# A change to a kernel

A Trainium2 kernel in Tile. Each change is traced through the code before it is run; then its result is given, and at the end why.

## The inputs

From the reference program:

~~~python
D_MODEL = 1024
BATCH = 1
SEQ = 512
DEPTH = 1
GRID_W = 64
CTX_LEN = 256
CHUNK = 128
RET_HEADS = 4
RET_DK = 128
RET_DV = 128
ML_HEADS = 4
ML_DH = 128
RET_W = RET_HEADS * RET_DK
RET_VW = RET_HEADS * RET_DV
ML_W = ML_HEADS * ML_DH
N_ML_GATES = 4 * ML_HEADS
FFN_HIDDEN = -((-8 * D_MODEL) // (3 * 256)) * 256
ROPE_BASE = 10000.0
EPS = 1e-6
IN_WIDTHS = (RET_W, RET_W, RET_VW, RET_VW, ML_W, ML_W, ML_W, ML_W, N_ML_GATES, D_MODEL, D_MODEL)
IN_COLS = sum(IN_WIDTHS)
DEPTH_2 = 4
N_MIXERS = 3
N_A = (DEPTH_2 + 2) // 3
N_B = (DEPTH_2 + 1) // 3
N_C = DEPTH_2 // 3
NORM_EPS = 1e-6
Q_BLOCK = 128
NEG_INF = -1e30
MOD_GAIN = 0.5
A_HEADS = 8
A_Q_RANK = 512
A_KV_RANK = 256
A_NOPE = 128
A_ROPE = 64
A_VDIM = 128
A_WIDTH = A_HEADS * A_VDIM
A_IN = A_Q_RANK + A_KV_RANK + A_ROPE + A_WIDTH
B_HEADS = 16
B_KV_HEADS = 4
B_GROUP = B_HEADS // B_KV_HEADS
B_HDIM = 64
B_WINDOW = 128
B_BLOCK = 128
B_WIDTH = B_HEADS * B_HDIM
B_KVW = B_KV_HEADS * B_HDIM
C_WIDTH = D_MODEL
def setup_inputs(seed=0):
    out = dict(first_inputs(seed))
    for name, value in second_inputs(seed + 1).items():
        if name != "x":
            out[name + "_2"] = value
    return out
def setup_inputs(seed=0):
    import zlib
    import numpy as np
    out = dict(_drawn_inputs(seed))
    spreads = {}
    factors = {'norm1_gain': 5.105,
     'norm2_gain': 8.0,
     'g_pre_2': 7.23,
     'g_post_2': 8.0,
     'a_g_q_2': 8.0,
     'a_g_kv_2': 8.0,
     'b_sink_2': 8.0,
     'c_conv_b_2': 5.258,
     'c_f_freq_2': 8.0}
    for name, (base, spread) in spreads.items():
        noise = np.random.default_rng([zlib.crc32(name.encode()), seed]).standard_normal(out[name].shape)
        drawn = base * np.exp(spread * noise) if base else spread * noise
        out[name] = __import__('jax').numpy.asarray(drawn.astype(out[name].dtype))
    for name, factor in factors.items():
        out[name] = (out[name] * factor).astype(out[name].dtype)
    return out
~~~

## The kernel

This version passes the check below. Parts that the changes do not touch are left out, as marked.

~~~python
import math
from contextlib import ExitStack
from itertools import islice
import numpy as np
import concourse.bass as bass
import concourse.tile as tile
from concourse import mybir
F32 = mybir.dt.float32
F32R = mybir.dt.float32r
AF = mybir.ActivationFunctionType
ALU = mybir.AluOpType
AX = mybir.AxisListType
PSUM = bass.MemoryType.PSUM
DRAM = bass.MemoryType.DRAM
D = 1024
N = 512
NC = 256
KT = D // 128
FFN = 2816
# ... lines 20 to 39 left out
    cols = (t % 64).astype(np.float32)
    out = []
    for width, dup in ((128, 1), (64, 2)):
# ... lines 43 to 51 left out
def host_constants():
    p = np.arange(128)[:, None]
    ident = np.eye(128, dtype=np.float32)
    rc, rs, ac, as_ = _rope_tables()
# ... lines 56 to 64 left out
    first = {"rc": rc, "rs": rs, "tpos": np.ascontiguousarray(tpos), "dist": dist}
    second = {"ac": ac, "as": as_}
    return {"parts": parts, "first": first, "second": second}
def conv_constants():
# ... lines 69 to 102 left out
    lo, hi = math.log(1e-2) / 1.5, math.log(1e-2) / 0.3
# ... lines 104 to 106 left out
def pack(parts):
    off, cols, o = {}, [], 0
# ... lines 109 to 117 left out
def mix(*items):
    live = [[g, n, 0] for g, n in items if g is not None]
    while live:
        x = min(live, key=lambda x: x[2] / x[1])
        try:
            next(x[0])
        except StopIteration:
            live.remove(x)
            continue
        x[2] += 1
        yield
def weave(*items):
    for _ in mix(*items):
        pass
def chain(*gens):
    for g in gens:
        yield from g
LATE = "g_pre_2"
class HL:
    def __init__(self, hi, lo):
        self.hi, self.lo = hi, lo
    def __getitem__(self, key):
# ... lines 140 to 148 stand in the diff
        self.late.append(sq)
# ... lines 150 to 174 stand in the diff
    def __init__(self, tc, I, coff, dbg=None):
        self.tc, self.nc, self.I, self.coff = tc, tc.nc, I, coff
        self.dbg = dbg or {}
        self.st = ExitStack()
    def pool(self, name, bufs=1, space=None, st=None):
        kw = {"space": space} if space is not None else {}
        return (st or self.st).enter_context(self.tc.tile_pool(name=name, bufs=bufs, **kw))
    def dump(self, name, ap):
        if name in self.dbg:
            for k, t in enumerate(ap):
                self.nc.sync.dma_start(self.dbg[name][:, k, :], t)
    def setup(self):
        nc, I = self.nc, self.I
# ... lines 188 to 194 left out
        self.bp = self.pool("big", BIG)
        self.sp = self.pool("small", 4)
# ... lines 197 to 199 left out
        self.xd = self.dp.tile([KT, 128, N], F32, name="xd")
        self.cd = self.dp.tile([KT, 128, NC], F32, name="cd")
        self.gd = [self.dp.tile([KT, 128, n], F32, name="gd" + str(n)) for n in (N, NC)]
        self.od = [self.dp.tile([KT, 128, n], F32, name="od" + str(n)) for n in (N, NC)]
# ... lines 204 to 209 left out
        self.ident = self.c["ident"]
        self.ones1 = self.cp.tile([128, 1], F32, name="ones1")
# ... lines 212 to 214 left out
        self.eps = self.cp.tile([128, 1], F32, name="eps")
# ... lines 216 to 262 left out
    def col(self, name, r0, n=1):
        o = self.po[name] + r0
        return self.pc[:, o:o + n]
    def mm(self):
        return self.pp.tile([128, 512], F32, tag="mm", name="mm")
    def mm2(self):
        return self.p2.tile([128, 1024], F32, tag="mm2", name="mm2")
    def t(self, n=512, dt=F32):
# ... lines 271 to 283 stand in the diff
        if n == 512:
            return [self.b() for _ in range(kt)]
        out = []
        for k in range(0, kt, 2):
            p = self.b()
            out += [p[:, 0:256], p[:, 256:512]]
        return out[:kt]
    def split(self, dst, src):
        self.nc.scalar.copy(dst.hi, src)
        self.nc.vector.tensor_tensor(dst.lo, src, dst.hi.bitcast(F32), ALU.subtract)
    def wload(self, W, r0, kt, c0, n):
        raw = self.wr.tile([128, 1024], F32, tag="raw", name="raw")[:, :kt * n].rearrange("p (k c) -> p k c", k=kt)
        self.nc.sync.dma_start(raw, W[r0:r0 + 128 * kt, c0:c0 + n].rearrange("(k p) c -> p k c", p=128))
        return raw
    def wslot(self, kt, n):
        h, l = (self.wh.tile([128, 1024], F32R, tag=x, name=x)[:, :kt * n].rearrange("p (k c) -> p k c", k=kt)
                for x in ("whi", "wlo"))
        return HL(h, l)
    def wm(self, W, r0, kt, c0, n=128):
# ... lines 303 to 314 stand in the diff
        nc = self.nc
        n = len(pairs)
        for i, (l, r) in enumerate(pairs):
            nc.tensor.matmul(ps, l.hi, r.hi, start=start and i == 0, stop=False)
            nc.tensor.matmul(ps, l.hi, r.lo, start=False, stop=False)
            nc.tensor.matmul(ps, l.lo, r.hi, start=False, stop=stop and i == n - 1)
    def proj(self, w, act, n, c0=0, m=128):
        ps = self.mm()[:m, :n]
        self.mac(ps, [(x[:, c0:c0 + m], a) for x, a in zip(w, act)])
# ... lines 324 to 329 stand in the diff
        tm = []
        for j in range(nt):
            a, b = self.b(), self.b()
            for h, t in enumerate((a, b)):
                nc.sync.dma_start(t, src[128 * j:128 * j + 128, 512 * h:512 * h + 512])
            tm.append((a, b))
        yield
        for k in range(KT):
            ps = self.mm()
            for j in range(nt):
                nc.tensor.transpose(ps[:, 128 * j:128 * j + 128], tm[j][k // 4][:, 128 * (k % 4):128 * (k % 4) + 128], self.ident)
            (nc.scalar.copy if k % 2 else nc.vector.tensor_copy)(dst[k], ps[:, :n])
            yield
    def mod(self, W, w0, cond, bias, dst_x, dst_c):
        nc = self.nc
        acc = self.ap.tile([128, 256], F32, tag="acc", name="acc")
        for k2 in range(0, KT, 2):
            ps = self.mm()[:, :256]
            for k in (k2, k2 + 1):
                raw = self.wload(W, 128 * k, 1, w0, 1024)
# ... lines 350 to 366 left out
    def mod_stream(self):
# ... lines 368 to 374 left out
        for l in range(4):
            v = [self.c2.tile([128, 2, 8], F32, name=f"mod{l}{i}") for i in range(5)]
            self.mo[l] = (v[3], v[0], v[4])
            for i in range(3):
# ... lines 379 to 381 left out
                for j in range(2 if both else 1):
                    if i == 1:
                        nc.vector.scalar_tensor_tensor(v[3][:, j, :], v[1][:, j, :], 1.0, self.col("g_pre_2", 8 * l, 8), ALU.add, ALU.mult)
                    if i == 2:
                        nc.vector.tensor_tensor(v[4][:, j, :], v[2][:, j, :], self.col("g_post_2", 8 * l, 8), ALU.mult)
                self.have.add(6 + 3 * l + i)
                yield
    def mods(self, n):
        return islice(self.stream, n), n
    def need(self, i):
# ... lines 392 to 398 stand in the diff
    def rstd1(self, x):
        r = Rms(self, N, DH, 1, None)
        r.add(x)
        return r
    def apply(self, x, bc, n, G, S, dst, kt):
        nc = self.nc
        for k in range(kt):
            t = self.t(n)
            nc.vector.scalar_tensor_tensor(t, x[k], G[:, k:k + 1], bc, ALU.mult, ALU.mult)
            d = dst[k]
            if S is None:
                self.split(d, t)
            else:
                nc.scalar.activation(d.hi, t, AF.Identity, bias=S[:, k:k + 1])
                nc.vector.scalar_tensor_tensor(d.lo, t, S[:, k:k + 1], d.hi.bitcast(F32), ALU.add, ALU.subtract)
            yield
    def norm_apply(self, *a):
        for _ in self.apply(*a):
            pass
    def hl(self, pool, shape, tag):
        return HL(pool.tile(shape, F32R, tag=tag + "h", name=tag + "h"), pool.tile(shape, F32R, tag=tag + "l", name=tag + "l"))
# ... lines 420 to 423 left out
        nc.scalar.activation(a, a, AF.Exp, scale=-1.0)
# ... lines 425 to 434 left out
    def first_block(self):
        nc, I = self.nc, self.I
        st = ExitStack()
        c1 = mp = self.pool("c1", 1, st=st)
        C, X = self.actf(KT, NC), self.actf(KT, N)
        first = self.rows(False, nc.sync)
# ... lines 441 to 447 left out
        late = self.rows(True, nc.gpsimd)
# ... lines 449 to 455 left out
        def spill():
# ... lines 457 to 460 left out
        mv = self.mv
# ... lines 462 to 481 left out
        W = I["w_in"][0]
# ... lines 483 to 583 left out
            nc.vector.scalar_tensor_tensor(sw, sw, scale, cf["rs"], ALU.mult, ALU.mult)
# ... lines 585 to 660 left out
                    nc.vector.tensor_tensor(sw, sw, cf["rs"], ALU.mult)
# ... lines 662 to 687 left out
        def ret_chain(pair):
            o = out[pair, False]
            for u in range(2):
# ... lines 691 to 708 left out
                S = yield from scores(o.K[u], o.q[u])
# ... lines 710 to 737 left out
        def ml_chain(pair):
            o = out[pair, True]
            for u in range(2):
                h = 2 * pair + u
                S = yield from scores(o.K[u], o.q[u])
                zs = []
                for d in range(2):
# ... lines 745 to 763 left out
                    for n, i in enumerate(range(4) if d == 0 else range(3, -1, -1)):
                        bias = cw[:, 2 + i, r:r + 1]
                        dd = self.t()
                        sl = slice(128 * i, 128 * i + 128)
                        nc.scalar.activation(dd[:, sl], dg[:, sl], AF.Exp, bias=bias)
                        w = slice(128 * i, N) if d == 0 else slice(0, 128 * i + 128)
                        rest = slice(128 * i + 128, N) if d == 0 else slice(0, 128 * i)
# ... lines 771 to 773 left out
                        P = HL(self.t(dt=F32R), self.t(dt=F32R))[:, w]
# ... lines 775 to 812 left out
        merged = self.acts(KT, N)
        def merge():
            for k in range(KT):
                if k >= nbg:
                    yield from bgate(k)
                a, b = sg.pop((k, 4112)), sg.pop((k, 5136))
                for t, nm, y in ((a, "w_ret_up", yret), (b, "w_ml_up", yml)):
                    nc.vector.tensor_tensor(t, self.proj(self.wm(I[nm][0], 0, 4, 128 * k), y, N), t, ALU.mult)
                    yield
                nc.vector.tensor_tensor(a, a, b, ALU.add)
                self.split(merged[k], a)
        weave((merge(), 22), self.mods(4))
# ... lines 825 to 869 stand in the diff
        nc.gpsimd.dma_start(self.sink, I["b_sink_2"].rearrange("a h -> (a h)").partition_broadcast(128))
        self.swm = self.c2.tile([128, 384], F32R, name="swm")
        zz = self.t(384)
        nc.vector.memset(zz, 0.0)
# ... lines 874 to 880 stand in the diff
        self.cs = {}
# ... lines 882 to 964 stand in the diff
            self.nc.scalar.copy(sw[a:a + 32, :], ps[a + 32:a + 64, :])
            self.nc.scalar.copy(sw[a + 32:a + 64, :], ps[a:a + 32, :])
# ... lines 967 to 982 left out
        ps = self.mm()
# ... lines 984 to 986 left out
    def softmax(self, S, P, rd, scale, sink=None):
# ... lines 988 to 994 left out
        nc.scalar.activation(P, S, AF.Exp, bias=s[:, 1:2], scale=scale, accum_out=s[:, 2:3])
# ... lines 996 to 999 left out
    def transposed(self, blocks):
        ps = self.mm()
        for i, b in enumerate(blocks):
            self.nc.tensor.transpose(ps[:, 128 * i:128 * i + 128], b, self.ident)
        n = 128 * len(blocks)
        d = HL(self.t(n, F32R), self.t(n, F32R))
        self.split(d, ps[:, :n])
# ... lines 1007 to 1020 stand in the diff
            if len(late) > lag:
                second()
                yield
        while late:
            second()
            yield
    def mla(self, j, ctx_out, bg):
        nc, I = self.nc, self.I
        W, Wq, Wkv = I["a_w_in_2"][j], I["a_w_q_2"][j], I["a_w_kv_2"][j]
        scale = 192 ** -0.5
        ns = (N, NC)
        kv32 = [self.actf(2, N), self.actf(2, NC)]
        q32 = [None, None]
        qn = [None, None]
        kvn = [self.acts(2, N), self.acts(2, NC)]
# ... lines 1036 to 1048 stand in the diff
                    nc.scalar.copy(q32[i][c], ps)
                    rq[i].add(q32[i][c])
                    if c == 3:
                        qn[i] = self.acts(4, n)
                        self.norm_apply(q32[i], rq[i].rstd(), n, self.col("a_g_q_2", 4 * j, 4), None, qn[i], 4)
                elif c < 6:
                    nc.scalar.copy(kv32[i][c - 4], ps)
                    rkv[i].add(kv32[i][c - 4])
                    if c == 5:
                        self.norm_apply(kv32[i], rkv[i].rstd(), n, self.col("a_g_kv_2", 2 * j, 2), None, kvn[i], 2)
                elif c == 6:
                    self.split(kr[i], self.rope64(ps) if i == 0 else ps)
                else:
                    t = self.t(n)
                    nc.scalar.activation(t, ps, AF.Silu)
# ... lines 1064 to 1072 stand in the diff
                return [t[:, k, :] for k in range(KT)]
            return f
        order = [4, 5, 6] + list(range(7, 15)) + [0, 1, 2, 3]
        weave((self.stream_tiles([(load(c), use(c, 0), use(c, 1) if ctx_out or c in (4, 5, 6) else None) for c in order], WB - 2), 30), bg)
        H = {}
        def prep(hp):
            vp = self.wslot(2, 256)
            for u in range(2):
                raw = self.wload(Wkv, 0, 2, 512 * hp + 256 * u, 256)
# ... lines 1082 to 1091 left out
            V = []
            for i, t0 in ((1, 0), (0, 0), (0, 2)):
                ps = self.mm()
                for u in range(2):
                    self.proj_t(kvn[i], 128 * (t0 + u), vp, ps[:, 256 * u:256 * u + 256])
                d = self.bhl()
                self.split(d, ps)
                V += [d[:, 0:256], d[:, 256:512]]
                yield
# ... lines 1101 to 1109 stand in the diff
                t = self.wslot(4, 128)
                self.split(rp[:, :, 64 * u:64 * u + 64], raw[:, :, 128:192])
                self.split(t, raw[:, :, 0:128])
                o = H[2 * hp + u]
                o.update(q=[], qs=[x[u] if x else None for x in qs])
                for i, n in ((0, N), (1, NC))[:2 if ctx_out else 1]:
                    q = self.bhl(n)
# ... lines 1117 to 1119 left out
            rp = [rp[:, k, :] for k in range(4)]
# ... lines 1121 to 1124 left out
        def stageA(h, i):
            o = H[h]
            n = (N, NC)[i]
            o["P", i], o["rd", i] = [], self.sp.tile([128, 4], F32, tag="rd", name="rd")
            for qt in range(n // 128):
                sl = slice(128 * qt, 128 * qt + 128)
# ... lines 1131 to 1135 left out
                    nc.tensor.matmul(dst, o["qs"][i][:, sl], kr[x].hi, start=False, stop=False)
                    nc.tensor.matmul(dst, o["qs"][i][:, sl], kr[x].lo, start=False, stop=True)
                tot = 768 if i == 0 else 256
                P = self.P(tot)
# ... lines 1140 to 1162 left out
        for h in range(8):
            two = ctx_out
# ... lines 1165 to 1171 left out
    def swa(self, bg):
        nc, I = self.nc, self.I
        W = I["b_w_in_2"][0]
        scale = 64 ** -0.5
        ns = (N, NC)
# ... lines 1177 to 1179 left out
        V, ks, gq, gs = [], {}, {}, {}
        def vproj():
            wv = self.wv(W, 1280)
            for i, t0 in ((0, 0), (0, 2), (1, 0)):
                ps = self.mm()
                for u in range(2):
                    self.proj_t(self.h[i], 128 * (t0 + u), wv, ps[:, 256 * u:256 * u + 256])
                d = self.bhl()
                self.split(d, ps)
# ... lines 1189 to 1197 stand in the diff
                    r = self.t(n)
                    nc.scalar.copy(r, ps)
                for v in range(2):
                    a, b = slice(64 * v, 64 * v + 64), slice(64 - 64 * v, 128 - 64 * v)
                    hi, lo = ks[i, g + v] = self.bhl(n).both()
                    nc.scalar.copy(hi[a, :], r[a, :])
                    nc.vector.tensor_tensor(lo[a, :], r[a, :], hi[a, :].bitcast(F32), ALU.subtract)
                    nc.scalar.copy(hi[b, :], hi[a, :].bitcast(F32))
# ... lines 1206 to 1233 stand in the diff
                                          for u in range(2)], 0)
        U = {}
        def stageA(g, i, qt):
            sl = slice(128 * qt, 128 * qt + 128)
# ... lines 1238 to 1241 left out
            for v in range(4):
# ... lines 1243 to 1252 left out
                P = self.P(nb + 256)
# ... lines 1254 to 1258 left out
        def stageB(g, i, qt):
            Ps, rd, blocks, sl = U.pop((g, i, qt))
# ... lines 1261 to 1292 left out
    def filter_setup(self):
        nc, I = self.nc, self.I
# ... lines 1295 to 1323 left out
        for z, n in zip(zs, (N, NC)):
            ps = self.mm()
            nc.tensor.matmul(ps[0:64, :n], w1, z, start=True, stop=True)
            h = sine(ps[0:64, :n], n, sm[:, 3:4])
            yield
# ... lines 1329 to 1335 stand in the diff
            yield
    def filters(self):
        ahead = None
        for x in ((0, 0), (0, 1), (1, 0), (1, 1), None):
            head = self.filter_head(*x) if x else None
# ... lines 1341 to 1343 left out
            ahead = x and (*x, *head)
    def filter_head(self, cg, o):
        nc, I = self.nc, self.I
# ... lines 1347 to 1349 left out
        nc.sync.dma_start(wb, W3[:, 2048 + 1024 * o + 512 * cg:2048 + 1024 * o + 512 * cg + 512])
        dl = self.b()
# ... lines 1352 to 1358 stand in the diff
            nc.vector.tensor_tensor(l[0:64, :], t, w[0:64, :].bitcast(F32), ALU.subtract)
            nc.scalar.copy(w[64:128, :], w[0:64, :].bitcast(F32))
            ws.append((w, l[0:64, :]))
        return dl, ws
    def filter_unit(self, cg, o, dl, ws):
        nc, I = self.nc, self.I
        for i, nt in ((0, 2), (1, 1)):
# ... lines 1366 to 1410 left out
    def hyena(self, bg):
        nc, I = self.nc, self.I
        W = I["c_w_in_2"][0]
        ns = (N, NC)
        F, G = [], []
        def tables():
# ... lines 1417 to 1421 left out
            for lst, nm in ((F, "k_dftc"), (G, "k_idftc")):
                a = self.b()
                nc.sync.dma_start(a, I[nm])
                lst.append(a)
        def table(lst, i, s, kt, m, w):
            if i == 0:
                return lst[s][:, 256 * kt + m:256 * kt + m + w]
            return lst[4][:, 128 * s + m:128 * s + m + w]
# ... lines 1430 to 1439 stand in the diff
                    nc.scalar.activation(t, ps, AF.Silu)
                    g = U[c, i, 2][u]
                    nc.vector.tensor_tensor(g, g, t, ALU.mult)
                    return
                d = U[c, i, q][u]
                nc.scalar.activation(d, ps, AF.Identity, scale=self.col("c_conv_w_2", 24 + r), bias=self.col("c_conv_b_2", r))
                nc.vector.scalar_tensor_tensor(d[:, 1:n], ps[:, 0:n - 1], self.col("c_conv_w_2", r), d[:, 1:n], ALU.mult, ALU.add)
# ... lines 1447 to 1453 stand in the diff
            half, nt = n // 2, n // 256
            z = U.pop((c, i, 0))
            for o in range(2):
                gx = U.pop((c, i, 1 + o))
# ... lines 1458 to 1476 left out
                for jt in range(nt):
                    kk = self.wr.tile([128, 1024], F32, tag="raw", name="raw")
                    nc.sync.dma_start(kk, self.ks[i][o, jt, c])
                    ps2 = self.mm2()
                    for par in range(2):
# ... lines 1482 to 1487 left out
                        m1, m2, y = self.t(), self.t(), self.P(512)
# ... lines 1489 to 1497 left out
                for u in range(2):
# ... lines 1499 to 1511 left out
                    if o:
                        nc.sync.dma_start(self.od[i][2 * c + u], gx[u])
                    yield
                z = gx
        weave((dense(0, WB - 2), 16))
        tables()
# ... lines 1518 to 1538 stand in the diff
            elif l == 1:
# ... lines 1540 to 1564 stand in the diff
    from concourse.bass_utils import run_bass_kernel_spmd
    nc = bacc.Bacc("TRN2", target_bir_lowering=False, num_devices=1)
    arrays = {n: np.ascontiguousarray(v) for n, v in inputs.items()}
    coff = {}
    for n, p in host_constants().items():
# ... lines 1570 to 1573 left out
    I = {n[3:-5]: nc.dram_tensor(n, v.shape, mybir.dt.from_np(v.dtype), kind="ExternalInput").ap() for n, v in arrays.items()}
# ... lines 1575 to 1579 left out
~~~

## The check

Each version is built for the chip and then run in the instruction-level simulator with its race detector on. The run must end, and the outputs must be finite and agree with the reference within bounds. A version can fail by a data race, a semaphore race, a deadlock, NaN or inf, wrong values, a read of memory that it has not written, or a refusal by the build. The simulator fills memory that was never written with NaN and refuses most reads of bytes that still belong to an earlier tile. Tile gives a tile its slot at its first write; tiles of one tag take their slots in the order in which the code first writes them, while other ready work may be reordered; a deadlock over slots is found when the kernel is built.

## Change 1, to the kernel above

~~~diff
--- before.py
+++ after.py
@@ -140,9 +140,16 @@
         return HL(self.hi[key], self.lo[key])
     def both(self):
         return self.hi, self.lo
+class Bank:
+    def __init__(self, ps):
+        self.ps, self.o = ps, 0
+    def take(self, n):
+        self.o += n
+        return self.ps[:, self.o - n:self.o]
 class Rms:
-    def __init__(self, k, n, width, count, ps):
-        self.k, self.n, self.width, self.count, self.ps, self.i, self.late = k, n, width, count, ps, 0, []
+    def __init__(self, k, n, width, count, bank):
+        self.k, self.n, self.width, self.count, self.i, self.late = k, n, width, count, 0, []
+        self.cols = bank and bank.take(count * n // 128)
     def add(self, x):
         sq = self.k.t(self.n)
         self.k.nc.scalar.activation(sq, x, AF.Square)
@@ -150,25 +157,22 @@
         while len(self.late) > RL:
             self.sum(self.late.pop(0))
     def sum(self, sq):
-        nc, n = self.k.nc, self.n
+        for j in range(self.n // 128):
+            c = self.count * j + self.i
+            self.k.nc.tensor.matmul(self.cols[:, c:c + 1], sq[:, 128 * j:128 * j + 128], self.k.ones1, start=True, stop=True)
         self.i += 1
-        for j in range(n // 128):
-            def add(start=False):
-                return nc.tensor.matmul(self.ps[:, j:j + 1], sq[:, 128 * j:128 * j + 128], self.k.ones1, start=start,
-                                        stop=self.i == self.count and j == n // 128 - 1)
-            if self.i == 1 and j == 0:
-                self.first = add(True)
-            else:
-                with self.k.tc.issue_after(self.first.ins):
-                    add()
     def rstd(self):
         nc, nt = self.k.nc, self.n // 128
-        if self.ps is None:
-            self.ps = self.k.mm()
+        if self.cols is None:
+            self.cols = Bank(self.k.mm()).take(self.count * nt)
         while self.late:
             self.sum(self.late.pop(0))
-        s = self.k.sp.tile([128, 8], F32, tag="rs", name="rs")
-        nc.scalar.activation(s[:, :nt], self.ps[:, :nt], AF.Sqrt, bias=self.k.eps, scale=1.0 / self.width)
+        s = self.k.sp.tile([128, 12], F32, tag="rs", name="rs")
+        v = self.cols
+        if self.count > 1:
+            v = s[:, 8:8 + nt]
+            nc.vector.tensor_reduce(v, self.cols.rearrange("p (j i) -> p j i", i=self.count), AX.X, ALU.add)
+        nc.scalar.activation(s[:, :nt], v, AF.Sqrt, bias=self.k.eps, scale=1.0 / self.width)
         nc.vector.reciprocal(s[:, 4:4 + nt], s[:, :nt])
         return self.k.over_columns([s[:, 4 + j:5 + j] for j in range(nt)], 128)
 class Kern:
@@ -271,13 +275,13 @@
         return self.tp.tile([128, 512], dt, tag="t", name="t")[:, :n]
     def P(self, n=512, dt=F32):
         return self.Pp.tile([128, 768], dt, tag="P", name="P")[:, :n]
-    def b(self, dt=F32):
-        return self.bp.tile([128, 512], dt, tag="b", name="b")
+    def b(self, n=512, dt=F32):
+        return self.bp.tile([128, 512], dt, tag="b", name="b")[:, :n]
     def bhl(self, n=512):
         if n <= 256:
-            t = self.b(F32R)
+            t = self.b(dt=F32R)
             return HL(t[:, 0:n], t[:, 256:256 + n])
-        return HL(self.b(F32R)[:, :n], self.b(F32R)[:, :n])
+        return HL(self.b(dt=F32R)[:, :n], self.b(dt=F32R)[:, :n])
     def acts(self, kt, n):
         return [self.bhl(n) for _ in range(kt)]
     def actf(self, kt, n):
@@ -303,12 +307,19 @@
         t = self.wslot(kt, n)
         self.split(t, self.wload(W, r0, kt, c0, n))
         return [t[:, k, :] for k in range(kt)]
-    def wheld(self, W, c0, slot):
-        hi, lo = ([slot(dt=F32R)[:, 0:512].rearrange("p (k c) -> p k c", k=4) for _ in range(2)] for _ in range(2))
-        raw = self.wload(W, 0, KT, c0, 128)
-        for i in range(2):
-            self.split(HL(hi[i], lo[i]), raw[:, 4 * i:4 * i + 4, :])
-        return [HL(hi[k // 4][:, k % 4, :], lo[k // 4][:, k % 4, :]) for k in range(KT)]
+    def wheld(self, W, c0, slot, r0=0, kt=KT):
+        if slot is None:
+            return self.wm(W, r0, kt, c0)
+        per = 6 if kt == 6 and slot == self.P else 4
+        raw = self.wload(W, r0, kt, c0, 128)
+        out = []
+        for k in range(0, kt, per):
+            n = min(per, kt - k)
+            hi, lo = (slot(128 * n, F32R) for _ in range(2))
+            t = HL(hi.rearrange("p (k c) -> p k c", k=n), lo.rearrange("p (k c) -> p k c", k=n))
+            self.split(t, raw[:, k:k + n, :])
+            out += [t[:, x, :] for x in range(n)]
+        return out
     def wv(self, W, c0):
         return self.wm(W, 0, 4, c0, 256) + self.wm(W, 512, 4, c0, 256)
     def mac(self, ps, pairs, start=True, stop=True):
@@ -324,6 +335,20 @@
         return ps
     def proj_t(self, act, t0, w, ps):
         self.mac(ps, [(a[:, t0:t0 + 128], x) for x, a in zip(w, act)])
+    def lead(self, loads, h, first=None):
+        b2 = self.mm2()
+        banks = [b2[:, 0:512], b2[:, 512:1024], self.mm()]
+        ws = [f(x) for f, x in zip(loads, (self.P, self.P, None))]
+        if first:
+            yield from first(ws)
+        for w, ps in zip(ws, banks):
+            self.mac(ps[:, 0:256], [(x, a[:, 0:256]) for x, a in zip(w, h)])
+            yield
+        for k in range(KT):
+            for w, ps in zip(ws, banks):
+                self.mac(ps[:, 256:512], [(w[k], h[k][:, 256:512])], k == 0, k == KT - 1)
+            yield
+        return ws, banks
     def load_T(self, src, n, dst):
         nc = self.nc
         nt = n // 128
@@ -392,7 +417,7 @@
         while i not in self.have:
             next(self.stream)
     def rstd(self, xs, n, width):
-        r = Rms(self, n, width, len(xs), self.mm())
+        r = Rms(self, n, width, len(xs), Bank(self.mm()))
         for x in xs:
             r.add(x)
         return r.rstd()
@@ -825,45 +850,84 @@
         X = self.actf(KT, N)
         for k in range(KT):
             nc.sync.dma_start(X[k], self.xd[k])
-        def wout():
-            for k in range(KT):
-                ps = self.proj(self.wm(I["w_out"][0], 0, KT, 128 * k), merged, N)
-                nc.vector.scalar_tensor_tensor(X[k], ps, mv[2][:, 0, k:k + 1], X[k], ALU.mult, ALU.add)
-                rs.add(X[k])
-                yield
-        rs = Rms(self, N, D, KT, self.mm2())
-        weave((wout(), 8), self.mods(2))
-        self.dump("xmix", X)
+        halves = [slice(0, 256), slice(256, 512)]
+        def passes(W, r0, kt, act, gate, slots, rs):
+            ws = [None] * KT
+            for g, sl in enumerate(halves):
+                for k in range(KT) if g == 0 else (5, 6, 7, 3, 4, 0, 1, 2):
+                    if g == 0:
+                        ws[k] = self.wheld(W, 128 * k, slots[k], r0, kt)
+                    ps = self.proj(ws[k], [a[:, sl] for a in act], 256)
+                    nc.vector.scalar_tensor_tensor(X[k][:, sl], ps, gate[:, 0, k:k + 1], X[k][:, sl], ALU.mult, ALU.add)
+                    rs[g].add(X[k][:, sl])
+                    yield
+        def norm2(g):
+            sl = halves[g]
+            yield from self.apply([x[:, sl] for x in X], rs[g].rstd(), 256, G2, mv[3][:, 0, :], [x[:, sl] for x in h2], KT)
+        def sums(width):
+            b2 = self.mm2()
+            return [Rms(self, 256, width, KT, Bank(b2[:, 512 * g:512 * g + 512])) for g in range(2)]
+        self.need(4)
         G2 = c1.tile([128, 8], F32, name="G2")
         nc.vector.scalar_tensor_tensor(G2, mv[4][:, 0, :], 1.0, self.col("norm2_gain", 0, 8), ALU.add, ALU.mult)
         h2 = self.acts(KT, N)
-        weave((self.apply(X, rs.rstd(), N, G2, mv[3][:, 0, :], h2, KT), 8))
+        rs = sums(D)
+        b, P = self.b, self.P
+        out = passes(I["w_out"][0], 0, KT, merged, mv[2], [b, b, b, P, P, None, None, None], rs)
+        weave((islice(out, KT), KT), self.mods(2))
+        weave((out, KT), (norm2(0), KT))
         Wi, Wo = I["w_ffn_in"][0], I["w_ffn_out"][0]
+        def weights(j, s):
+            return lambda slot=None: self.wheld(Wi, FFN * s + 128 * j, slot)
+        early = {}
+        def head():
+            todo = [(0, 0), (0, 1), (1, 0)]
+            ws, banks = yield from self.lead([weights(*x) for x in todo], h2)
+            early.update(zip(todo, banks))
+        weave((norm2(1), 8), (head(), 11))
+        def hidden(j0, nj):
+            hid = self.acts(nj, N)
+            for j in range(j0, j0 + nj):
+                gs = self.t()
+                ps = [early.pop((j, x)) if (j, x) in early else self.proj(weights(j, x)(), h2, N) for x in range(2)]
+                nc.scalar.activation(gs, ps[0], AF.Silu)
+                nc.vector.tensor_tensor(gs, ps[1], gs, ALU.mult)
+                self.split(hid[j - j0], gs)
+                yield
+            return hid
         def ffn():
-            for g, (j0, nj) in enumerate(((0, 8), (8, 8), (16, 6))):
-                hid = self.acts(nj, N)
-                for j in range(j0, j0 + nj):
-                    gs = self.t()
-                    nc.scalar.activation(gs, self.proj(self.wm(Wi, 0, KT, 128 * j), h2, N), AF.Silu)
-                    nc.vector.tensor_tensor(gs, self.proj(self.wm(Wi, 0, KT, FFN + 128 * j), h2, N), gs, ALU.mult)
-                    self.split(hid[j - j0], gs)
+            for j0 in (0, 8):
+                hid = yield from hidden(j0, 8)
+                for k in range(KT):
+                    ps = self.proj(self.wm(Wo, 128 * j0, 8, 128 * k), hid, N)
+                    nc.vector.scalar_tensor_tensor(X[k], ps, mv[5][:, 0, k:k + 1], X[k], ALU.mult, ALU.add)
                     yield
-                for k in range(KT):
-                    ps = self.proj(self.wm(Wo, 128 * j0, nj, 128 * k), hid, N)
-                    nc.vector.scalar_tensor_tensor(X[k], ps, mv[5][:, 0, k:k + 1], X[k], ALU.mult, ALU.add)
-                    if g == 2:
-                        rs.add(X[k])
-                    yield
-        rs = Rms(self, N, D, KT, self.mm2())
-        weave((ffn(), 46), self.mods(14))
-        bc = rs.rstd()
-        rs = Rms(self, N, D, KT, self.mm2())
-        for k in range(KT):
-            nc.vector.scalar_tensor_tensor(X[k], X[k], self.col("final_gain", k), bc, ALU.mult, ALU.mult)
-            rs.add(X[k])
-        self.dump("x1", X)
+        weave((ffn(), 32), self.mods(14))
+        self.need(7)
+        last = hidden(16, 6)
+        hid = []
+        def collect():
+            hid.extend((yield from last))
+        weave((collect(), 6), (self.context(), 17))
+        rs = sums(D)
+        r2 = sums(D)
+        self.h[0] = self.acts(KT, N)
+        m = self.mo[0]
+        def norm3(g):
+            sl = halves[g]
+            x = [t[:, sl] for t in X]
+            bc = rs[g].rstd()
+            for k in range(KT):
+                nc.vector.scalar_tensor_tensor(x[k], x[k], self.col("final_gain", k), bc, ALU.mult, ALU.mult)
+                r2[g].add(x[k])
+                nc.sync.dma_start(self.xd[k][:, sl], x[k])
+                yield
+            yield from self.apply(x, r2[g].rstd(), 256, m[0][:, 0, :], m[1][:, 0, :], [t[:, sl] for t in self.h[0]], KT)
+        out = passes(Wo, 2048, 6, hid, mv[5], [b, P, P, P, P, None, None, None], rs)
+        weave((islice(out, KT), KT))
+        weave((out, KT), (norm3(0), 16))
         st.close()
-        return X, rs
+        self.pending = norm3(1)
     def second_setup(self):
         nc, I = self.nc, self.I
         self.sink = self.c2.tile([128, 16], F32, name="sink")
@@ -874,7 +938,7 @@
         nc.vector.tensor_copy(zz[:, 0:128], self.c["mcaus"])
         nc.vector.tensor_copy(zz[:, 256:384], self.c["mrev"])
         nc.vector.tensor_copy(self.swm, zz)
-        self.mo, self.have = {}, set()
+        self.mo, self.have, self.h = {}, set(), {}
         self.mv = [self.c2.tile([128, 2, 8], F32, name=f"mv{i}") for i in range(6)]
         self.stream = self.mod_stream()
     def axial(self):
@@ -882,83 +946,86 @@
         for k, (o, n) in self.coff["second"].items():
             self.cs[k] = self.b()
             self.nc.sync.dma_start(self.cs[k], self.I["k_second"][:, o:o + n])
-    def pre(self, m, X, rs, j, n, spill, out):
-        h = out[j] = self.acts(KT, n)
-        g = self.apply(X, rs.rstd(), n, m[0][:, j, :], m[1][:, j, :], h, KT)
-        for k in range(KT):
-            if spill is not None:
-                self.nc.sync.dma_start(spill[k], X[k])
-            next(g)
-            yield
-    def post(self, m, y, rs, X, rs2, j, n):
-        nc = self.nc
-        bc = rs.rstd()
-        for k in range(KT):
-            t = self.t(n)
-            nc.vector.scalar_tensor_tensor(t, y[k], m[2][:, j, k:k + 1], bc, ALU.mult, ALU.mult)
-            nc.vector.tensor_tensor(X[k], X[k], t, ALU.add)
-            if rs2 is not None:
-                rs2.add(X[k])
-            yield
-    def lagged(self, nk, two, lag):
-        out = [(0, k) for k in range(nk)]
-        if two:
-            for k in range(nk):
-                out.insert(min(2 * k + lag, len(out)), (1, k))
-        return out
-    def layer_end(self, l, W, two):
+    def layer_end(self, l, W):
         nc = self.nc
         m = self.mo[l]
-        ns = (N, NC)[:1 + two]
-        acts, ys, X, rs = [], [], [], []
-        rp = self.mm2()
-        for i, n in enumerate(ns):
-            a = self.acts(KT, n)
+        groups = ([(1, 0)] if l < 3 else []) + [(0, 0), (0, 256)]
+        b2 = self.mm2()
+        banks = [Bank(b2[:, 512 * z:512 * z + 512]) for z in range(2)]
+        h = {0: self.acts(KT, N), 1: self.acts(KT, NC)} if l < 3 else None
+        slots = [self.b] * 3 + [self.P] * 2 + [None] * 3
+        ws = {}
+        class Group:
+            pass
+        def product(z):
+            o = Group()
+            i, t0 = groups[z]
+            acts = []
+            for k in range(0, KT, 2):
+                t = self.t()
+                nc.sync.dma_start(t.rearrange("p (k c) -> p k c", k=2), self.od[i][k:k + 2, :, t0:t0 + 256].rearrange("k p c -> p k c"))
+                a = self.bhl()
+                self.split(a, t)
+                acts += [a[:, 0:256], a[:, 256:512]]
+            o.y = [self.b() for _ in range(KT // 2)]
+            o.rs = Rms(self, 256, D, KT, banks[z % 2])
+            for k in (5, 6, 7, 3, 4, 0, 1, 2) if z == len(groups) - 1 else range(KT):
+                if z == 0:
+                    ws[k] = self.wheld(W, 128 * k, slots[k])
+                ps = self.proj(ws[k], acts, 256)
+                y = o.y[k // 2][:, 256 * (k % 2):256 * (k % 2) + 256]
+                nc.vector.tensor_copy(y, ps)
+                o.rs.add(y)
+                yield
+            live[z] = o
+        def rest(z):
+            o = live.pop(z)
+            i, t0 = groups[z]
+            dram = (self.xd, self.cd)[i]
+            def load(k):
+                t = self.t()
+                nc.sync.dma_start(t.rearrange("p (k c) -> p k c", k=2), dram[k:k + 2, :, t0:t0 + 256].rearrange("k p c -> p k c"))
+                return t
+            ahead = [load(0), load(2)]
+            bc = o.rs.rstd()
+            if l < 3:
+                r2 = Rms(self, 256, D, KT, banks[z % 2])
             for k in range(KT):
-                t = self.t(n)
-                nc.sync.dma_start(t, self.od[i][k])
-                self.split(a[k], t)
-            acts.append(a)
-            ys.append(self.actf(KT, n))
-            rs.append(Rms(self, n, D, KT, rp[:, 512 * i:512 * i + 512]))
-        order = self.lagged(KT, two, KT - 1)
-        ws = {}
-        def product(part):
-            for i, k in part:
-                if i == 0:
-                    slot = self.P if 3 <= k < 5 else self.b if 5 <= k < 7 else None
-                    ws[k] = self.wheld(W, 128 * k, slot) if two and slot else self.wm(W, 0, KT, 128 * k)
-                ps = self.proj(ws.pop(k) if i == len(ns) - 1 else ws[k], acts[i], ns[i])
-                nc.vector.tensor_copy(ys[i][k], ps)
-                rs[i].add(ys[i][k])
-                yield
-        def residual(i, n):
-            x = self.actf(KT, n)
-            for k in range(KT):
-                nc.sync.dma_start(x[k], (self.xd, self.cd)[i][k])
-            X.append(x)
-        cut = order.index((0, KT - 1)) + 1
-        weave((product(order[:cut]), cut))
-        for i, n in enumerate(ns):
-            residual(i, n)
-        if l == 3:
-            weave((self.post(m, ys[0], rs[0], X[0], None, 0, N), 8))
-            return X
-        self.need(6 + 3 * l + 5)
-        rp2 = self.mm2()
-        r2 = [Rms(self, n, D, KT, rp2[:, 512 * i:512 * i + 512]) for i, n in enumerate(ns)]
-        h = self.h = {}
-        m2 = self.mo[l + 1]
-        def rest(i, n):
-            yield from self.post(m, ys[i], rs[i], X[i], r2[i], i, n)
-            spill = (self.xd, self.cd if l < 2 else None)[i]
-            yield from self.pre(m2, X[i], r2[i], i, n, spill, h)
-        weave((rest(0, N), 16), (product(order[cut:]), len(order) - cut))
-        self.pending = rest(1, NC)
-        return X
-    def flush(self, n=None):
-        for _ in islice(self.pending, n):
-            pass
+                y = o.y[k // 2]
+                if k % 2 == 0:
+                    x = ahead.pop(0)
+                    if k + 4 < KT:
+                        ahead.append(load(k + 4))
+                s = slice(256 * (k % 2), 256 * (k % 2) + 256)
+                nc.vector.scalar_tensor_tensor(y[:, s], y[:, s], m[2][:, i, k:k + 1], bc, ALU.mult, ALU.mult)
+                nc.vector.tensor_tensor(y[:, s], y[:, s], x[:, s], ALU.add)
+                if l < 3:
+                    r2.add(y[:, s])
+                    if k % 2 and (i == 0 or l < 2):
+                        nc.sync.dma_start(dram[k - 1:k + 1, :, t0:t0 + 256].rearrange("k p c -> p k c"), y.rearrange("p (k c) -> p k c", k=2))
+                elif k % 4 == 3:
+                    self.store(o.y[k // 2 - 1:k // 2 + 1], t0, 128 * (k - 3))
+                yield
+            if l < 3:
+                m2 = self.mo[l + 1]
+                y = [t[:, s] for t in o.y for s in (slice(0, 256), slice(256, 512))]
+                yield from self.apply(y, r2.rstd(), 256, m2[0][:, i, :], m2[1][:, i, :], [t[:, t0:t0 + 256] for t in h[i]], KT)
+        live = {}
+        if l < 3:
+            self.need(6 + 3 * l + 5)
+        for z in range(len(groups)):
+            weave((product(z), KT), (rest(z - 1), 16) if z else (None, 1))
+        self.pending = rest(len(groups) - 1)
+        self.h = h
+    def store(self, ys, t0, c0):
+        nc = self.nc
+        for j in range(2):
+            ps, o = self.mm(), self.b()
+            for k in range(4):
+                a = 256 * (k % 2) + 128 * j
+                nc.tensor.transpose(ps[:, 128 * k:128 * k + 128], ys[k // 2][:, a:a + 128], self.ident)
+            (nc.scalar.copy if j else nc.vector.tensor_copy)(o, ps)
+            nc.sync.dma_start(self.out[t0 + 128 * j:t0 + 128 * j + 128, c0:c0 + 512], o)
     def swap32(self, ps, n):
         sw = self.t(n)
         for a in (0, 64):
@@ -1007,14 +1074,28 @@
         return d
     def stream_tiles(self, items, lag):
         late = []
+        if self.pending:
+            lead, items = items[:3], items[3:]
+            def context(ws):
+                for (_, _, f), w in zip(lead, ws):
+                    if f:
+                        f(self.proj(w, self.h[1], NC))
+                        yield
+            g = self.lead([x[0] for x in lead], self.h[0], context)
+            banks = []
+            def run():
+                banks.extend((yield from g)[1])
+            yield from mix((self.pending, 16), (run(), 14))
+            self.pending = None
+            for (_, f, _), ps in zip(lead, banks):
+                f(ps)
+                yield
         def second():
-            self.flush()
             w, f = late.pop(0)
-            f(w)
+            f(self.proj(w, self.h[1], NC))
         for load, fx, fc in items:
             w = load()
-            fx(w)
-            self.flush(6)
+            fx(self.proj(w, self.h[0], N))
             yield
             if fc is not None:
                 late.append((w, fc))
@@ -1036,13 +1117,13 @@
         kr = [self.bhl(), self.bhl(NC)]
         self.axial()
         gd = self.gd
-        r1, r2 = self.mm2(), self.mm2()
-        rkv = [Rms(self, n, 256, 2, r1[:, 512 * i:512 * i + 512]) for i, n in enumerate(ns)]
-        rq = [Rms(self, n, 512, 4, r2[:, 512 * i:512 * i + 512]) for i, n in enumerate(ns)]
+        b2 = self.mm2()
+        banks = [Bank(b2[:, 512 * i:512 * i + 512]) for i in range(2)]
+        rkv = [Rms(self, n, 256, 2, banks[i]) for i, n in enumerate(ns)]
+        rq = [Rms(self, n, 512, 4, banks[i]) for i, n in enumerate(ns)]
         def use(c, i):
             n = ns[i]
-            def f(w):
-                ps = self.proj(w, self.h[i], n)
+            def f(ps):
                 if c < 4:
                     if c == 0:
                         q32[i] = self.actf(4, n)
@@ -1064,9 +1145,9 @@
                     nc.sync.dma_start(gd[i][c - 7], t)
             return f
         def load(c):
-            def f():
+            def f(slot=None):
                 if c != 6:
-                    return self.wm(W, 0, KT, 128 * c if c < 6 else 832 + 128 * (c - 7))
+                    return self.wheld(W, 128 * c if c < 6 else 832 + 128 * (c - 7), slot)
                 t, raw = self.wslot(KT, 128), self.wload(W, 0, KT, 768, 64)
                 self.split(t[:, :, 0:64], raw)
                 self.split(t[:, :, 64:128], raw)
@@ -1101,9 +1182,9 @@
             for u in range(2):
                 H[2 * hp + u]["V"] = [v[:, 128 * u:128 * u + 128] for v in V]
             rp = self.wslot(4, 128)
-            qs = [[self.b(F32R), self.b(F32R)], None]
+            qs = [[self.b(dt=F32R), self.b(dt=F32R)], None]
             if ctx_out:
-                t = self.b(F32R)
+                t = self.b(dt=F32R)
                 qs[1] = [t[:, 0:256], t[:, 256:512]]
             for u in range(2):
                 raw = self.wload(Wq, 0, 4, 384 * hp + 192 * u, 192)
@@ -1189,9 +1270,8 @@
                 V.extend([d[:, 0:256], d[:, 256:512]])
                 yield
         def keys(g, i):
-            def f(w):
+            def f(ps):
                 n = ns[i]
-                ps = self.proj(w, self.h[i], n)
                 if i == 0:
                     r = self.rope64(ps)
                 else:
@@ -1206,28 +1286,27 @@
                     nc.scalar.copy(lo[b, :], lo[a, :].bitcast(F32))
             return f
         def queries(g, u, i):
-            def f(w):
+            def f(ps):
                 if u == 0:
                     if i == 0:
-                        gq[g, i] = [self.b(F32R) for _ in range(4)]
+                        gq[g, i] = [self.b(dt=F32R) for _ in range(4)]
                     else:
-                        q = [self.b(F32R) for _ in range(2)]
+                        q = [self.b(dt=F32R) for _ in range(2)]
                         gq[g, i] = [q[0][:, 0:256], q[0][:, 256:512], q[1][:, 0:256], q[1][:, 256:512]]
-                ps = self.proj(w, self.h[i], ns[i])
                 self.stacks(self.rope64(ps) if i == 0 else ps, ns[i], *gq[g, i][2 * u:2 * u + 2])
             return f
         def gating(g, u, i):
-            def f(w):
+            def f(ps):
                 if u == 0:
                     gs[g, i] = self.actf(2, ns[i])
-                nc.scalar.activation(gs[g, i][u], self.proj(w, self.h[i], ns[i]), AF.Silu)
+                nc.scalar.activation(gs[g, i][u], ps, AF.Silu)
             return f
         def dense(g, lag=0):
             items = []
             if g % 2 == 0:
-                items.append((lambda: self.wm(W, 0, KT, 1024 + 64 * g), keys(g, 0), keys(g, 1)))
+                items.append((lambda slot=None: self.wheld(W, 1024 + 64 * g, slot), keys(g, 0), keys(g, 1)))
             for u in range(2):
-                items.append((lambda u=u: self.wm(W, 0, KT, 256 * g + 128 * u), queries(g, u, 0), queries(g, u, 1)))
+                items.append((lambda slot=None, u=u: self.wheld(W, 256 * g + 128 * u, slot), queries(g, u, 0), queries(g, u, 1)))
             yield from self.stream_tiles(items, lag)
         def gate(g):
             yield from self.stream_tiles([(lambda u=u: self.wm(W, 0, KT, 1536 + 256 * g + 128 * u), gating(g, u, 0), gating(g, u, 1))
@@ -1329,7 +1408,7 @@
             ps = self.mm()
             nc.tensor.matmul(ps[0:64, :n], w2, h, start=True, stop=True)
             h = sine(ps[0:64, :n], n, sm[:, 4:5])
-            f = self.b(F32R)[:, :n]
+            f = self.b(dt=F32R)[:, :n]
             nc.scalar.copy(f[0:64, :], h)
             nc.vector.tensor_tensor(f[64:128, :], h, f[0:64, :].bitcast(F32), ALU.subtract)
             self.fh.append(f)
@@ -1352,7 +1431,7 @@
         nc.sync.dma_start(dl, I["k_fdelta"][cg])
         ws = []
         for op in (ALU.add, ALU.subtract):
-            w, l = self.b(F32R), self.b(F32R)
+            w, l = self.b(dt=F32R), self.b(dt=F32R)
             t = self.t()[0:64, :]
             nc.vector.tensor_tensor(t, wf, wb, op)
             nc.scalar.copy(w[0:64, :], t)
@@ -1430,10 +1509,9 @@
         U = {}
         def use(c, q, u, i):
             n = ns[i]
-            def f(w):
+            def f(ps):
                 if u == 0 and q < 3:
                     U[c, i, q] = self.actf(2, n)
-                ps = self.proj(w, self.h[i], n)
                 r = 8 * q + 2 * c + u
                 if q == 3:
                     t = self.t(n)
@@ -1447,7 +1525,7 @@
                 nc.vector.scalar_tensor_tensor(d[:, 0:n - 1], ps[:, 1:n], self.col("c_conv_w_2", 48 + r), d[:, 0:n - 1], ALU.mult, ALU.add)
             return f
         def dense(c, lag=0):
-            yield from self.stream_tiles([(lambda q=q, u=u: self.wm(W, 0, KT, 1024 * q + 256 * c + 128 * u), use(c, q, u, 0), use(c, q, u, 1))
+            yield from self.stream_tiles([(lambda slot=None, q=q, u=u: self.wheld(W, 1024 * q + 256 * c + 128 * u, slot), use(c, q, u, 0), use(c, q, u, 1))
                                           for q in range(4) for u in range(2)], lag)
         def conv(i, c):
             n = ns[i]
@@ -1518,21 +1596,19 @@
         for c in range(4):
             cv = mix((conv(0, c), 16), (conv(1, c), 12))
             weave((cv, 28), (dense(c + 1), 16) if c < 3 else bg)
-    def second_block(self, X, rs):
+    def context(self):
         I = self.I
         C = self.actf(KT, NC)
-        self.h = {}
-        def ctx():
-            yield from self.load_T(I["ctx_2"][0], NC, C)
-            r = Rms(self, NC, D, KT, self.mm())
-            for x in C:
-                r.add(x)
-            yield from self.pre(self.mo[0], C, r, 1, NC, self.cd, self.h)
-            C.clear()
-        self.need(7)
-        weave((self.pre(self.mo[0], X, rs, 0, N, self.xd, self.h), 8))
-        X.clear()
-        self.pending = ctx()
+        h = self.h[1] = self.acts(KT, NC)
+        g = self.load_T(I["ctx_2"][0], NC, C)
+        yield from g
+        for k in range(KT):
+            self.nc.sync.dma_start(self.cd[k], C[k])
+        m = self.mo[0]
+        yield from self.apply(C, self.rstd(C, NC, D), NC, m[0][:, 1, :], m[1][:, 1, :], h, KT)
+    def second_block(self, out):
+        I = self.I
+        self.out = out
         for l, W in enumerate((I["a_w_out_2"][0], I["b_w_out_2"][0], I["c_w_out_2"][0], I["a_w_out_2"][1])):
             if l % 3 == 0:
                 self.mla(l // 3, l < 3, self.mods(12))
@@ -1540,25 +1616,13 @@
                 self.swa(self.mods(8))
             else:
                 self.hyena(self.mods(8))
-            self.h = {}
-            X = self.layer_end(l, W, l < 3)
-        return X[0]
-    def store_T(self, X, out):
-        nc = self.nc
-        for j in range(4):
-            for b in range(2):
-                o = self.b()
-                ps = self.mm()
-                for i in range(4):
-                    nc.tensor.transpose(ps[:, 128 * i:128 * i + 128], X[4 * b + i][:, 128 * j:128 * j + 128], self.ident)
-                (nc.scalar.copy if b else nc.vector.tensor_copy)(o, ps)
-                nc.sync.dma_start(out[128 * j:128 * j + 128, 512 * b:512 * b + 512], o)
+            self.layer_end(l, W)
+        weave((self.pending, 8))
 def body(tc, I, coff, out):
     k = Kern(tc, I, coff)
     k.setup()
-    X, rs = k.first_block()
-    X = k.second_block(X, rs)
-    k.store_T(X, out)
+    k.first_block()
+    k.second_block(out)
     k.st.close()
 def kernel(**inputs):
     import concourse.bacc as bacc
~~~

### Trace

1. The hunks, in order.
- `Bank`: hands out column ranges of a PSUM view. `Rms` takes `count * n // 128` columns, each sum is its own `start=True, stop=True` matmul, and `rstd` adds a `tensor_reduce`; tag `rs` grows to [128, 12].
- `b(n, dt)`; callers move to `dt=F32R`.
- `wheld`: any `kt`, `r0`, slot `b`, `P` or none (tags `whi`/`wlo`).
- `lead`: one `mm2` and one `mm` tile, three weights, half-width groups.
- `rstd` wraps `Bank`.
- `first_block` tail: two 256-token passes, `sums` on `mm2`, `early` banks, `context` woven in, `pending = norm3(1)`.
- `self.h = {}` in `second_setup`.
- `layer_end` rewritten in groups of 256 tokens; `store` replaces `store_T`; `pre`, `post`, `flush` removed.
- `stream_tiles` calls `lead` when `pending` is set; users receive `ps`.
- `mla`: `rkv` and `rq` share one `mm2` through two `Bank`s.
- `swa`, `hyena`, filters: signatures. `context`, `second_block`, `body`.

2. New `Rms`. Can one sum erase another in a shared bank? The Trainium skill, "PSUM — Partial Sum Buffer", states that a first matmul clears bits over the bank, not data. Every sum is complete in one matmul, so only an open foreign group could suffer. The banks come from `self.mm()` or `b2` tiles holding only `Rms` columns. Index: `c = count*j + i` matches `"p (j i) -> p j i"`. With n=256, count=8: columns 0..15, all written after eight sums, since `rstd` drains `late`. `s`: 0..3 root, 4..7 reciprocal, 8..11 reduce; nt ≤ 4 fits. The reduce has one PSUM input and writes fp32 SBUF. `rstd1` passes `None`, so `cols` is `None` until `rstd`. Closed.

3. Bank columns. `mla`: bank 0 gives 8 + 16, bank 1 gives 4 + 8. `layer_end`: bank 0 takes 16 for z=0, 16 for its `r2`, 16 for z=2, 16 for its `r2`: 64 of 512, disjoint.

4. Groups in `lead`. Per bank, the group on columns 0:256 runs to `stop` inside one `mac`. Then k=0 on 256:512 has `start=True`, clearing bits only, and k=1..7 accumulate. The three banks are distinct: two halves of 512 fp32 each, and one `mm` tile. Could a first-half start land inside the second-half group on the same bank? Both halves belong to one tile and are traced in order, and matmuls finish in queue order. Whether the scheduler keeps disjoint columns in trace order is not printed. The first half needs only columns ready earlier, and it is traced first.

5. Trace-order hazard: does `lead` read `h[k][:, 256:512]` before the pending generator has written it? In `mix` the least ratio runs and ties go to the first item. For `(norm2(1), 8), (head(), 11)`: head step s (count c = s−1) runs when c/11 < a/8. The read of k is step 4+k, c = 3+k, and needs a ≥ k+1. k=0: a > 2.18, so a=3. k=3: a > 4.36, a=5. k=6: a > 6.5, a=7 ≥ 7. k=7: a > 7.27, a=8. Every k is written first.

6. The same for `(pending, 16), (run(), 14)`. `pending` yields 8 times, then writes h[k] at step 9+k. With three context steps, c = 6+k, and the run needs a > 16(6+k)/14. k=0: a=7, but 9 is needed. This suggests a read before the write, so the counts are rechecked. `context` yields 3 times (c=0,1,2), the first halves take c=3,4,5, and k=0 runs with c=6. It runs when 6/14=0.4286 < a/16, first true at a=7 (0.4375). `norm3(1)` after 7 steps has scaled x[0..6] only; `apply` has not begun. Its 9th step writes `self.h[0][0][:, 256:512]`. So `mac(ps[:, 256:512], [(w[0], h[0][:, 256:512])], ...)` is traced before the write.

7. The sequence for layer 0, `mla(0, True)`, lead items c=4,5,6, each with a context user. Ratios p=a/16, r=c/14: P(a=1), R(c=1), P(2), R(2), then 2/16=.125 < .143 P(3), R(3), .1875 < .214 P(4), R(4), .25 < .286 P(5), R(5), .3125 < .357 P(6), .375 > .357 R(6), .375 < .4286 P(7), .4375 > .4286 R: the seventh step of `run`, which is k=0. Steps 1–3 were context, 4–6 first halves. The count holds. Next: .4375 < .5 P(8), tie P(9) writes h[0], R(k=1) at c=7 reads h[1], written only at P(10). Middle: k=4 at c=10 needs a > 11.4, a=12, h[4] needs 13. Last: k=7 at c=13 needs a > 14.86, a=15, h[7] needs 16. Every k is read ahead of its write in trace order.

8. Who wrote those bytes? `self.h[0] = self.acts(KT, N)` makes fresh [128, 512] `b` tiles. `norm3(0)` writes only `halves[0]`, columns 0:256, of hi and lo. Columns 256:512 have no writer under this name before `norm3(1)`'s `apply`. Dependencies follow trace history, so the matmul is a read followed by a write: `apply`'s `activation(d.hi, ...)` waits for the matmul, not the reverse. The matmul reads the second half of a recycled `b` slot, bytes of an earlier tile. `weave(..., bg)` outside only interleaves `mods` and advances neither inner count. The simulator refuses such a read. Does `rstd` or `context` add yields? `rstd()` is a plain call evaluated inside step 9; each `f(...)` is a plain call followed by one `yield`. None are added.

9. Does anything fail before that point? First block: `norm2(0)` against the second pass touches disjoint halves; `rs[0]` has eight adds after `islice(out, KT)`. `norm3(0)` likewise follows its first pass. `wheld` with kt=6: `P` gives 768 columns, `b` gives 512 + 256, `raw` 768 ≤ 1024. `early` pops (0,0), (0,1), (1,0) in `todo` order. `context` follows `need(7)`. `norm3(1)` after `st.close()` uses `b`, `t`, `mm2` tiles and `self.mo`, none printed as owned by `st`.

10. Slots. `mm2`: `sums` in the tail holds two tiles; `r2`'s lives to step 9 of `pending`, while `mla`'s `b2` and `lead`'s `b2` are written and `rs`'s is freed at step 1. That is up to three live at once. Held weights: `P` takes 4 tiles for w_out slots 3,4 at 512 each doubled (8 tiles: 2 per 4 k, twice, two slots), 8 in the kt=6 pass. The `bufs` of `p2`, `Pp`, `wh` and `BIG` are left out, so a slot deadlock at build can be neither shown nor excluded.

11. Later layers. `rest` also yields 8 + 8, so `swa` and `hyena` leads with three context steps repeat step 7. Layer 3 has items 4,5,6 with context users too. `store` at k=3,7 transposes finished `y` tiles into distinct rows and columns of `out`.

12. Weighing. The read of columns 256:512 of `self.h[0]` ahead of their write follows from the printed counts 16 and 14 and holds on every schedule, first at k=0 of the layer-0 `lead`. A slot deadlock or lack of space would come earlier but rests on unprinted sizes. The forecast is a refused read of stale tile bytes.

Verdict before the run: it reads memory that it has not written, or goes out of bounds (chance of passing: 4 in 100).

### Result

The version read memory that it had not written, or went out of bounds.

~~~text
RuntimeError: Attempt to read data for sbuf tensor b_9252 (id: 1524) accessed memory that's potentially conflicting with
  - b_8800 (line 279, 
~~~

## Trying a fix

Steps 6 to 8 found it. `b_9252` is likely a tile of `self.h[0]`; `b_8800`, from line 279 (the `return` in `b`), is likely the slot's earlier tile; the message is cut there. Weights 16 and 14 must become two phases, so each write precedes its read.

~~~diff
--- before.py
+++ after.py
@@ -1086,5 +1086,8 @@
             def run():
                 banks.extend((yield from g)[1])
-            yield from mix((self.pending, 16), (run(), 14))
+            r = run()
+            n = 3 + sum(1 for x in lead if x[2])
+            yield from mix((islice(self.pending, 8), 8), (islice(r, n), n))
+            yield from mix((self.pending, 8), (r, 8))
             self.pending = None
             for (_, f, _), ps in zip(lead, banks):
~~~

The first phase ends after eight scaling steps and the context and first-half steps. In the second, ties go to `pending`, so `h[k]` is written immediately before `lead` reads it, for k 0 to 7. The same holds after each of the first three `layer_end` calls. PSUM tiles held stay the same ones, so a new slot deadlock is unlikely. The remaining risk is the left-out part of `swa`, where `vproj` may read `self.h[0]` while `pending` still runs, and wrong values that the stop hid. Chance of passing: 75 in 100.

The patched version passed the check.

The run confirms the two-phase order: the refused read is gone and nothing else failed, so the forecast's worry about `vproj`, a guess at left-out lines of `swa`, did not come true in the check; the patched version was not run on a chip. The patch cures the fault and keeps `lead`. It gives up the freer ratio mixing of the two generators, and still relies on hand-kept counts of 8, as `(norm2(1), 8), (head(), 11)` does.

## Why change 1 failed

The rule comes from the code: `mix` advances the generator with the smaller ratio, so its counts set trace order, and Tile draws its dependencies from that order. A read traced before a write does not wait for it.

Before the change the halves did not exist: `pre` wrote whole tiles of `self.h[0]` inside a `weave` that ran to its end before the next layer's products, and only the context part stayed pending, which `second` drained with `self.flush()` before its product.

A chip would be harmed too (not run): the matmuls would multiply leftover bytes in place of tokens 256 to 511.

The trace in hindsight. Steps 6 to 8 decided it, and they hold.

Step 10 rested on the left-out `bufs`; the build succeeded, so slots and space sufficed. Step 9 rested on unprinted pool ownership. Step 4 left the scheduler's order on disjoint columns open; the patched version keeps those groups and passed, which settles it for the simulator only.

Step 11's repeat of the fault in later layers was not run by itself, and for `swa` the calling lines are left out. The patched version orders `pending` and `lead` in the same way after each of the first three `layer_end` calls, and all layers passed.

To carry over. When a change interleaves a producing generator with its consumer through ratio counts such as those of `mix`, run the counts by hand and check for each k that the write is traced before the read. Count the yields the producer spends before its first write.
